# Two layers of attention, gated convolution, spatial gating and gated feed-forward

A Trainium2 kernel in raw Bass, and a series of changes to it. Each change is traced through the code, then its result is given.

The kernel runs two layers over 512 tokens of width 1024 held in `xT`. Weight units arrive through four `raw` buffers; the Activation queue (ACT) rounds each into `w_hi`, the Vector queue (DVE) forms the remainder `w_lo`, and PE multiplies both into four PSUM banks. Inside a layer, `pair` handles two heads at a time: scores in the three `z` banks, softplus and exponentials in `t_s`, and head norms, attention outputs and spatial mixing through the one bank `misc`. Work buffers such as `S0`, `S1`, `S2`, `N0` and `N1` are reused many times. Semaphores with running counts order the engines, and `drain` orders dependent instructions on one engine.

## The inputs

The reference program's inputs, by name, type and shape:

~~~text
x: float32 [1, 512, 1024]
mix_norm_g: float32 [2, 1024]
w_in: float32 [2, 1024, 7168]
b_gate: float32 [2, 3072]
conv_w: float32 [2, 3, 512]
conv_b: float32 [2, 512]
sgu_ln_g: float32 [2, 512]
sgu_ln_b: float32 [2, 512]
sgu_w: float32 [2, 4, 128, 128]
sgu_b: float32 [2, 4, 128]
q_norm_g: float32 [2, 64]
k_norm_g: float32 [2, 64]
w_branch_out: float32 [2, 3, 512, 1024]
w_o: float32 [2, 1024, 1024]
ffn_norm_g: float32 [2, 1024]
w_gate_up: float32 [2, 1024, 5632]
w_down: float32 [2, 2816, 1024]
~~~

## The kernel

This version passes the check below. Parts that the changes do not touch are left out, as marked.

~~~python
from contextlib import ExitStack
import concourse.bass as bass
from concourse import mybir
P = 128
T = 512
NT = T // P
D = 1024
KD = D // P
L = 2
CH = D // 2
KC = CH // P
HD = 64
PAIRS = CH // (2 * HD)
DFF = 2816
KF = DFF // P
PARTS = [(0, 8), (8, 8), (16, 6)]
EPS = 1e-6
MASKED = -1e30
C_B, C_C, C_X, C_U, C_SV, C_Q, C_K, C_V, C_G = [CH * i for i in range(8)] + [8 * CH]
RAW = 4
AHEAD = 3
NK = 2
NB = 4
UP, UA, UM, UO = 10, 8 * 3 + 6, 4 * KD, KD
UF = [2 * n + KD for _, n in PARTS]
B_P, B_A, B_M, B_O = 0, UP, UP + UA, UP + UA + UM
B_F = [B_O + UO, B_O + UO + UF[0], B_O + UO + UF[0] + UF[1]]
UL = B_F[2] + UF[2]
assert UL % RAW == 0
R_GM, R_GF, R_BG, R_CW, R_CB, R_GQ, R_GK, R_G0, NPAR = 0, 8, 16, 40, 52, 56, 57, 58, 66
Z_BLOCKS = [(0, [0]), (1, [1, 3]), (2, [2])]
Z_AT = {0: 0, 1: 0, 3: 384, 2: 0}
S_AT = {0: 0, 1: 512, 3: 896, 2: 1024}
S_COLS = [(0, 512), (512, 512), (1024, 256)]
WARM = 8
M_P, M_PAIR, M_PAIR_LAST = 2, 5, 2
M_SQ, M_SK, M_E0, M_MIX, M_E1 = range(5)
M_LAST_E0, M_LAST_MIX = 0, 1
V_TURN = [2, 3, 0, 1]
M_LAYER = M_P + (PAIRS - 1) * M_PAIR + M_PAIR_LAST + 1
CHAINS = 2 + 2 * PAIRS
F32 = mybir.dt.float32
F32R = mybir.dt.float32r
ALU = mybir.AluOpType
ACT = mybir.ActivationFunctionType
class Units:
    def __init__(self, quad, off=0):
        self.quad, self.off = quad, off
    def count(self, c, credit=0):
        return self.quad * 4 + (self.off + c + 1 + credit)
    def round(self, c, step=1):
        return self.quad * step + ((self.off + c) // 4 + 1) * step
    def slot(self, c):
        return (self.off + c) % 4
# ... lines 55 to 64 left out
def build(nc, x, params, w_units, sgu_ln_g, sgu_ln_b, sgu_w, sgu_b, out):
    ctx = ExitStack()
    with ctx:
        plan = [(nc.sbuf_base + 31) // 32 * 32]
        def sb(name, shape, dt=F32, at=None):
            size = 4
            for n in shape[1:]:
                size *= n
            if at is None:
                at = plan[0]
                plan[0] += (size + 31) // 32 * 32
            t = nc.alloc_sbuf_tensor_at(name, shape, dt, offset=at)
            offsets[name] = at
            return t
        offsets = {}
        def sem(name):
            return ctx.enter_context(nc.semaphore(name))
# ... lines 82 to 111 left out
        QT = sb("QT", [P, T])
        KT = sb("KT", [P, T])
# ... lines 114 to 127 left out
        s_hi = sb("s_hi", [P, 1280], F32R)
        s_lo = sb("s_lo", [P, 1280], F32R)
        mid_hi = sb("mid_hi", [P, 8, T], F32R, at=over)
        mid_lo = sb("mid_lo", [P, 8, T], F32R, at=over + 8 * 4 * T)
        plan[0] = max(plan[0], over + 16 * 4 * T)
        conv_in = sb("conv_in", [P, 2 + T])
        N2 = conv_in[:, 2:2 + T]
        sq_sum, sq_one = S2[:, :], N1[:, :]
        eps = sb("eps", [P, 1])
        rt = sb("rt", [P, NT])
        ln_stats = sb("ln_stats", [P, NT, 6])
        ln_mv = sb("ln_mv", [P, NT, 2])
        ln_v = sb("ln_v", [P, NT])
# ... lines 141 to 145 left out
        bank = [ctx.enter_context(nc.psum_tensor(f"bank{i}", [P, T], F32)) for i in range(NB)]
        z = [ctx.enter_context(nc.psum_tensor(f"z{i}", [P, T], F32)) for i in range(3)]
        misc = ctx.enter_context(nc.psum_tensor("misc", [P, T], F32))
# ... lines 149 to 216 left out
        a_hi = sem("a_hi")
        a_lo = sem("a_lo")
        yc_half_ok = sem("yc_half_ok")
        yc_sum = sem("yc_sum")
        yc_hi_ok = sem("yc_hi_ok")
        yc_ok = sem("yc_ok")
        ya_pre = sem("ya_pre")
        ya_hi_ok = sem("ya_hi_ok")
        ya_ok = sem("ya_ok")
        u_raw = sem("u_raw")
        u_ok = sem("u_ok")
        yb_pre = sem("yb_pre")
        yb_hi_ok = sem("yb_hi_ok")
# ... lines 230 to 242 left out
        def _(sp):
# ... lines 244 to 251 left out
            def load_x(k):
                sp.dma_start(xT[:, k, :], x[:, k, :]).then_inc(x_in[k], 16)
            def load_half(c, half):
                tile = raw[c][:, :, :].rearrange("p k n -> p (k n)")[:, half * T:half * T + T]
                sp.dma_start(tile, first_units[c][:, half, :]).then_inc(raw_full[c] if half else first_in[c], 16)
            for k in range(2 * NK):
                load_x(k)
# ... lines 259 to 265 left out
            for l in range(L):
                pl = places(l)
                for c in range(UP):
                    if l > 0 or c >= RAW:
                        load(pl["P"], c)
                    if l > 0 and c == 3:
                        sp.wait_ge(xg_ok, l * (2 * KD) + KD)
                        sp.dma_start(par[:, :], params[l]).then_inc(par_in, 16)
                    if c == 4:
                        sp.dma_start(ln_g[:, :], sgu_ln_g[l].partition_broadcast(P)).then_inc(ln_in, 16)
# ... lines 276 to 305 left out
        def _(pool):
            def triangle(t, keep, fill, base, mult, step):
                nc.gpsimd.affine_select(out=t, in_=t, compare_op=keep, fill=fill, base=base,
                                        pattern=[[step, P]], channel_multiplier=mult)
# ... lines 310 to 318 left out
            def add_squares(nth):
                pool.wait_ge(sq_one_ok, (nth + 1) * KD + 2)
                nc.gpsimd.tensor_tensor(sq_sum, N0[:, :], N1[:, :], ALU.add).then_inc(sq_added, 2)
                pool.drain()
                for c in range(2, KD):
                    pool.wait_ge(sq_one_ok, (nth + 1) * KD + c + 1)
                    nc.gpsimd.tensor_tensor(sq_sum, sq_sum, (N0, N1)[c % 2][:, :], ALU.add).then_inc(sq_added, 1)
                    pool.drain()
                nc.gpsimd.tensor_copy(sq_hi[:, :], sq_sum)
                pool.drain()
                nc.gpsimd.tensor_tensor(sq_lo[:, :], sq_sum, sq_hi[:, :].bitcast(F32), ALU.subtract).then_inc(sq_ok, 1)
                pool.drain()
            pool.sem_inc(sq_added, 2)
            pool.wait_ge(consts, 1)
            for l in range(L):
                pool.wait_ge(sw_in, l * 16 + 16)
                pool.sem_inc(passed, 1)
                for g in range(KC):
                    last = nc.gpsimd.affine_select(
# ... lines 338 to 340 left out
                pool.drain()
                pool.wait_ge(qk_raw, l * 8 + 1)
                for e in range(2):
                    other = slice(HD * (1 - e), HD * (1 - e) + HD)
                    last = nc.gpsimd.memset(q_lo[other, e, :].bitcast(F32), 0.0)
                last.then_inc(q_zero, 1)
                pool.drain()
                for half in range(2 if l + 1 < L else 1):
                    add_squares(l * 2 + half)
        @block.tensor
        def _(pe):
            mm = nc.tensor.matmul
            def unit(at, c, his, los, dsts=None, kc=KD, k0=0, ready=None, between=None):
                wh, wl = w_hi[at.slot(c)], w_lo[at.slot(c)]
                dsts = dsts or [bank[at.slot(c)]]
# ... lines 356 to 362 left out
                def w_lo_pass(k):
                    return mm(dsts[k // per][:, :], wl[:, k0 + k, :], his[k], start=False, stop=(k % per == per - 1))
# ... lines 365 to 378 left out
            def token_parts(at, c, u, acc):
                wide = lambda t: t[at.slot(c)][:, :, :].rearrange("p k n -> p (k n)")
                wh, wl = wide(w_hi), wide(w_lo)
                def part(n, kk, x, w, first=False, last=False):
                    k = u * NK + kk
                    return mm(acc[n][:, :], x[:, k, n * P:(n + 1) * P], w[:, kk * T:(kk + 1) * T], start=first, stop=last)
                return wh, wl, part
            def token_unit(at, c, u, acc, turn, frees=None, x_count=None, between=None):
                wh, wl, part = token_parts(at, c, u, acc)
                pe.wait_ge(hi_done, at.count(c))
# ... lines 389 to 418 left out
            def turn(dst, src):
                for n in range(4):
                    last = nc.tensor.transpose(dst[:, n * P:(n + 1) * P], src(n), ident)
                return last
            def factors_turned(l):
                pe.wait_ge(chain_done, l * CHAINS + 2)
                turn(bank_rows, lambda n: rstd[:, n * P:(n + 1) * P]).then_inc(rt_turned, 1)
            def scores(h3, j_pairs, e):
                pe.wait_ge(a_exp, h3 + 3)
# ... lines 428 to 450 left out
            def attend(h3, n_misc, v_count, head):
# ... lines 452 to 454 left out
                def value(i):
                    return v_all[:, head, i * P:i * P + P]
                def columns(i):
                    return slice(S_AT[i], S_AT[i] + T - P * i)
# ... lines 459 to 461 left out
                for i in reversed(range(NT)):
                    last = mm(misc[0:HD, P * i:T], value(i)[:, 0:HD], s_lo[:, columns(i)],
                              start=False, stop=(i == 0), skip_group_check=True)
                last.then_inc(misc_done, 1)
            def head_squares(n_misc, nth):
                pe.wait_ge(qk_sq, nth)
                pe.wait_ge(misc_free, n_misc + 1)
                mm(misc[:, :], head_ones[:, :], sq_hi[:, :], start=True, stop=False)
                mm(misc[:, :], head_ones[:, :], sq_lo[:, :], start=False, stop=True).then_inc(misc_done, 1)
            def row_squares(nth, dst):
                pe.wait_ge(sq_ok, nth)
                mm(dst[:, :], neg_ones[:, :], sq_hi[:, :], start=True, stop=False)
                mm(dst[:, :], neg_ones[:, :], sq_lo[:, :], start=False, stop=True).then_inc(sq_done, 1)
            def mix(n_misc, j, l):
# ... lines 476 to 478 left out
                for n in range(NT):
# ... lines 480 to 482 left out
                    last = mm(misc[:, cut], yb_lo[:, j, cut], sw_hi[:, j, :], start=False, stop=True)
                last.then_inc(misc_done, 1)
            def first_token_unit(c):
                at = places(0)["P"]
# ... lines 487 to 506 left out
            for l in range(L):
# ... lines 508 to 526 left out
                def pair(j, last, m0):
                    at = pl["A"](j)
                    h3 = l * 24 + j * 6
                    heads = l * 8 + j * 2
                    pairs = l * PAIRS + j
                    unit(at, 1, xh, xl)
                    unit(at, 2, xh, xl)
                    cumulate(h3, heads)
                    if last:
                        unit(at, 3, xh, xl)
                        scores(h3 + 3, pairs, 1)
                        unit(at, 4, xh, xl)
                        attend(h3, m0 + M_LAST_E0, l + 1, 2 * j)
                        unit(at, 5, xh, xl)
                        mix(m0 + M_LAST_MIX, j, l)
                        return
                    head_squares(m0 + M_SQ, heads + 3)
                    unit(at, 3, xh, xl)
                    head_squares(m0 + M_SK, heads + 4)
                    scores(h3 + 3, pairs, 1)
                    unit(at, 4, xh, xl)
                    attend(h3, m0 + M_E0, l + 1, 2 * j)
                    unit(at, 5, xh, xl)
                    mix(m0 + M_MIX, j, l)
                    unit(at, 6, xh, xl)
                    cumulate(h3 + 3, heads + 1)
                    unit(at, 7, xh, xl)
                    scores(h3 + 6, pairs + 1, 0)
                    unit(pl["A"](j + 1), 0, xh, xl)
                    attend(h3 + 3, m0 + M_E1, l + 1, 2 * j + 1)
# ... lines 557 to 568 left out
                def merge(m, first):
# ... lines 570 to 574 left out
                    if first:
                        attend(l * 24 + 21, m0, l + 1, 2 * PAIRS - 1)
                        pe.wait_ge(ya_ok, l * KC + KC)
                        pe.wait_ge(yb_ok, l * KC + KC)
                    pe.wait_ge(yb_bank_free, l * KD + m + 1)
                    unit(at, 2, abh, abl, [bank[at.slot(2)], bank_yb])
# ... lines 581 to 616 left out
                    def down(i, c):
                        unit(pl["WD"](p, i), c, mh[:n], ml[:n], kc=n, k0=KD - n,
                             ready=(mid_ok, mids + (KD + f0)) if c == 0 else None)
# ... lines 620 to 628 left out
        def _(act):
            af = nc.scalar.activation
            def split_hi(at, c, kc=KD):
                act.wait_ge(raw_full[at.slot(c)], at.round(c, 16))
                af(w_hi[at.slot(c)][:, 0:kc, :], raw[at.slot(c)][:, 0:kc, :], ACT.Copy).then_inc(hi_done, 1)
            def rms_chain(nth, src, count, freed=None):
                act.wait_ge(chain_done, nth + 1)
                op = af(N0[:, :], src[:, :], ACT.Identity, scale=1.0 / count, bias=eps[:, 0:1])
                if freed is not None:
                    op.then_inc(freed, 1)
                act.drain()
                af(N1[:, :], N0[:, :], ACT.Ln)
                act.drain()
                af(N1[:, :], N1[:, :], ACT.Exp, scale=-0.5)
                act.drain()
                af(N2, N1[:, :], ACT.Square).then_inc(chain, 1)
            def xg_round(n_new, c, gain):
                act.wait_ge(x_new, n_new)
                af(xg_hi[:, c, :], xT[:, c, :], ACT.Copy, scale=gain).then_inc(xg_hi_ok, 1)
            def square_one(n_one, c, dst):
                act.wait_ge(sq_added, n_one)
                act.sem_inc(passed, 1)
                af(dst[:, :], xT[:, c, :].rearrange("p a t -> p (a t)"), ACT.Square).then_inc(sq_one_ok, 1)
# ... lines 652 to 657 left out
            def k_round():
                for e in range(2):
                    own = slice(HD * e, HD * e + HD)
                    last = af(k_both[own, e, :], KT[own, :], ACT.Copy)
                last.then_inc(qk_hi, 1)
            def ln_exp_table():
                act.preload_act_table_set("natural_log_exp_and_others")
            def softplus_logs(h3):
                for g, (a, n) in enumerate(S_COLS):
                    act.wait_ge(z_masked, h3 + (g + 1))
                    af(t_s[:, a:a + n], z[g][:, 0:n], ACT.Abs)
                act.drain()
                for g, (a, n) in enumerate(S_COLS):
                    af(t_s[:, a:a + n], t_s[:, a:a + n], ACT.Exp, scale=-1.0)
                act.drain()
                for g, (a, n) in enumerate(S_COLS):
                    af(t_s[:, a:a + n], t_s[:, a:a + n], ACT.Ln, bias=1.0).then_inc(z_ln, 1)
            def softplus_hi(h3):
                for g, (a, n) in enumerate(S_COLS):
                    act.wait_ge(sp_ok, h3 + (g + 1))
                    af(s_hi[:, a:a + n], t_s[:, a:a + n], ACT.Copy).then_inc(sp_hi, 1)
            def fold_halves(h3):
                act.wait_ge(sp_ok, h3 + 3)
                af(fold[0:HD, :], t_s[HD:P, T:1280], ACT.Copy).then_inc(fold_up, 1)
            def fold_round(nth):
                act.wait_ge(fold_sum, nth + 1)
                af(fold_hl[0:HD, :], fold[0:HD, :], ACT.Copy).then_inc(fold_hi, 1)
            def head_square(n_raw, src):
                act.wait_ge(qk_raw, n_raw)
                af(S2[:, :], src[:, :], ACT.Square)
                af(sq_hi[:, :], src[:, :], ACT.Square).then_inc(qk_sq_hi, 1)
            def attention_exp(h3):
                for g, (a, n) in enumerate(S_COLS):
                    act.wait_ge(cum_done, h3 + (g + 1))
                    af(t_s[:, a:a + n], z[g][:, 0:n], ACT.Exp).then_inc(a_exp, 1)
                act.drain()
                for g, (a, n) in enumerate(S_COLS):
                    af(s_hi[:, a:a + n], t_s[:, a:a + n], ACT.Copy).then_inc(a_hi, 1)
            def yc_half(n_misc):
                act.wait_ge(misc_done, n_misc + 1)
                af(N1[0:HD, :], misc[HD:P, :], ACT.Copy).then_inc(yc_half_ok, 1)
            def yc_round(nth, j, e):
                rows = slice(HD * e, HD * e + HD)
                act.wait_ge(yc_sum, nth + 1)
                af(yc_hi[rows, bass.ds(j, 1), :].rearrange("p a t -> p (a t)"), N1[rows, :], ACT.Copy).then_inc(yc_hi_ok, 1)
            def ln_round(l, n):
                act.wait_ge(ln_pre, l * NT + n + 1)
                af(yb_hi[:, :, n * P:(n + 1) * P], (S0, S1)[n % 2][:, :].rearrange("p (g c) -> p g c", g=KC),
                   ACT.Copy).then_inc(ln_hi, 1)
            act.dma_start(par[:, :], params[0]).then_inc(par_in, 16)
            ln_exp_table()
            start = Units(0)
            def scaled_x(k):
                act.wait_ge(x_in[k], 16)
                af(xg_hi[:, k, :], xT[:, k, :], ACT.Copy, scale=par[:, R_G0 + k:R_G0 + k + 1]).then_inc(xg_hi_ok, 1)
            def square_x(k):
                af(gates[:, k, :], xT[:, k, :], ACT.Square).then_inc(sq_one_ok, 1)
            def first_split_hi(c, half):
                ks = slice(4 * half, 4 * half + 4)
                act.wait_ge(raw_full[c] if half else first_in[c], 16)
                af(w_hi[c][:, ks, :], raw[c][:, ks, :], ACT.Copy).then_inc(hi_done if half else first_hi, 1)
            act.wait_ge(par_in, 16)
            for k in range(2 * NK):
                scaled_x(k)
# ... lines 722 to 731 left out
            for l in range(L):
# ... lines 733 to 746 left out
                for n in (3, 0, 1, 2):
                    af(v_tok[:, n, :], sv_acc[n][:, :], ACT.Gelu, scale=rt[:, n:n + 1]
                       ).then_inc(bank_free[3] if n == 3 else sv_kept, 1)
                head_square(l * 8 + 1, QT)
                split_hi(at, 8)
                ln_exp_table()
                act.wait_ge(misc_done, m0 + 1)
                head_square(l * 8 + 2, KT)
                rms_chain(nchain + 1, misc, HD, misc_free)
# ... lines 756 to 765 left out
                af(ln_t[:, :], ln_r[:, :], ACT.Square).then_inc(ln_chain, 1)
                act.wait_ge(misc_done, m0 + 2)
                rms_chain(nchain + 2, misc, HD, misc_free)
                split_hi(at, 10)
# ... lines 770 to 790 left out
                def pair(j, last, m0):
# ... lines 792 to 795 left out
                    def flat(t):
                        return t[:, bass.ds(j, 1), :].rearrange("p a t -> p (a t)")
                    def ya_round():
                        act.wait_ge(ya_pre, pairs + 1)
                        af(flat(ya_hi), S1[:, :], ACT.Copy).then_inc(ya_hi_ok, 1)
                    def gelu_u():
                        act.wait_ge(u_raw, pairs + 1)
                        af(S2[:, :], S2[:, :], ACT.Gelu).then_inc(u_ok, 1)
                    def yb_round():
                        act.wait_ge(yb_pre, pairs + 1)
                        af(flat(yb_hi), N0[:, :], ACT.Copy).then_inc(yb_hi_ok, 1)
                    if not last:
                        head_square(heads + 3, QT)
                    split_hi(at, 3)
                    split_hi(at, 4)
                    if last:
                        split_hi(at, 5)
                        attention_exp(h3)
                        split_hi(at, 6)
                        act.wait_ge(a_lo, h3 + 3)
                        softplus_logs(h3 + 3)
                        yc_half(m0 + M_LAST_E0)
                        fold_halves(h3 + 3)
                        softplus_hi(h3 + 3)
                        yc_round(heads, j, 0)
                        split_hi(at, 7)
                        ya_round()
                        fold_round(heads + 1)
                        gelu_u()
                        split_hi(at, 8)
                        yb_round()
                        ln_exp_table()
                        return
                    nch = l * CHAINS + (j * 2 + 3)
                    split_hi(at, 5)
                    attention_exp(h3)
                    act.wait_ge(misc_done, m0 + M_SQ + 1)
                    head_square(heads + 4, KT)
                    rms_chain(nch, misc, HD, misc_free)
                    split_hi(at, 6)
                    act.wait_ge(qk_nrm, heads + 3)
                    act.wait_ge(misc_done, m0 + M_SK + 1)
                    rms_chain(nch + 1, misc, HD, misc_free)
                    act.wait_ge(a_lo, h3 + 3)
                    softplus_logs(h3 + 3)
                    act.wait_ge(qk_nrm, heads + 4)
# ... lines 842 to 847 left out
                    q_round()
                    split_hi(at, 8)
                    k_round()
                    attention_exp(h3 + 3)
                    split_hi(at, 9)
                    gelu_u()
                    ya_round()
                    split_hi(at, 10)
                    yb_round()
                    ln_exp_table()
                    act.wait_ge(a_lo, h3 + 6)
                    softplus_logs(h3 + 6)
                    yc_half(m0 + M_E1)
                    fold_halves(h3 + 6)
                    yc_round(heads + 1, j, 1)
                    softplus_hi(h3 + 6)
                    fold_round(heads + 2)
                softplus_logs(l * 24)
                fold_halves(l * 24)
                softplus_hi(l * 24)
                fold_round(l * 8)
                ln_round(l, 2)
                ln_round(l, 3)
                for j in range(PAIRS - 1):
                    pair(j, False, m0 + j * M_PAIR)
                m0 = m0 + (PAIRS - 1) * M_PAIR
                pair(PAIRS - 1, True, m0)
                m0 = m0 + M_PAIR_LAST
                act.wait_ge(ya_ok, l * KC + KC)
                act.wait_ge(par_ok, l + 1)
                def merge(m, first):
                    at = pl["M"](m)
                    nm = l * KD + m
                    def sigmoid(s, gate, bias):
                        af(s[:, :], gate, ACT.Sigmoid, bias=par[:, bass.ds(m + (R_BG + bias * KD), 1)]).then_inc(g_sig, 1)
                    split_hi(at, 3, KC)
                    if first:
# ... lines 885 to 899 left out
                    act.wait_ge(merged, nm + 2)
                    af(mid_hi[:, bass.ds(m, 1), :].rearrange("p a t -> p (a t)"), N0[:, :], ACT.Copy).then_inc(mid_hi_ok, 1)
                merge(0, True)
                with act.Fori(1, KD) as m:
# ... lines 904 to 910 left out
                def gate_up(p, i, first=False):
                    at = pl["GU"](p, i)
                    f0 = PARTS[p][0]
                    for c in range(4):
# ... lines 915 to 923 left out
                        if c % 2 == 0:
                            act.wait_ge(silu_in, nf + 1)
                            af(S0[:, :], S0[:, :], ACT.Silu).then_inc(silu_ok, 1)
                        else:
                            act.wait_ge(act_pre, nf + 1)
# ... lines 929 to 950 left out
        def _(dve):
            tt, ts, stt = nc.vector.tensor_tensor, nc.vector.tensor_scalar, nc.vector.scalar_tensor_tensor
            copy = nc.vector.tensor_copy
            def split_lo(at, c, kc=KD):
                dve.wait_ge(hi_done, at.count(c))
                r, h, w = raw[at.slot(c)], w_hi[at.slot(c)], w_lo[at.slot(c)]
                tt(w[:, 0:kc, :], r[:, 0:kc, :], h[:, 0:kc, :].bitcast(F32), ALU.subtract).then_inc(lo_done, 1)
            def scaled(at, c, dst):
                dve.wait_ge(unit_done, at.count(c, RAW))
                return tt(dst, bank[at.slot(c)][:, :], rstd[:, :], ALU.mult).then_inc(bank_free[at.slot(c)], 1)
            def newton(nth, dst):
                dve.wait_ge(chain, nth + 1)
                stt(N2, N0[:, :], -0.5, N2, ALU.mult, ALU.mult)
                dve.drain()
                stt(dst, N2, 1.5, N1[:, :], ALU.add, ALU.mult).then_inc(chain_done, 1)
                dve.drain()
            def causal(h3):
                for g, blocks in Z_BLOCKS:
                    first = [Z_AT[i] // P for i in blocks]
                    dst = z[g][:, :].rearrange("p (b q) -> p b q", q=P)[:, first[0]::(first[-1] - first[0]) or NT, :]
                    dve.wait_ge(z_done, h3 + (g + 1))
                    tt(dst, dst, limit[:, :].rearrange("p (a q) -> p a q", a=1).broadcast_to([P, len(first), P]),
                       ALU.min).then_inc(z_masked, 1)
            def softplus_sum(h3):
                for g, (a, n) in enumerate(S_COLS):
                    dve.wait_ge(z_ln, h3 + (g + 1))
                    stt(t_s[:, a:a + n], z[g][:, 0:n], 0.0, t_s[:, a:a + n], ALU.max, ALU.add).then_inc(sp_ok, 1)
            def softplus_lo(h3):
                for g, (a, n) in enumerate(S_COLS):
                    dve.wait_ge(sp_hi, h3 + (g + 1))
                    tt(s_lo[:, a:a + n], t_s[:, a:a + n], s_hi[:, a:a + n].bitcast(F32), ALU.subtract).then_inc(sp_lo, 1)
            def fold_sums(nth):
                half = slice(0, HD)
                dve.wait_ge(fold_up, nth + 1)
                tt(fold[half, :], fold[half, :], t_s[half, T:1280], ALU.add)
                dve.drain()
                tt(fold[half, 5 * P:], fold[half, 5 * P:], fold[half, 3 * P:4 * P], ALU.add)
                dve.drain()
                tt(fold[half, P:3 * P], fold[half, P:3 * P], fold[half, 4 * P:], ALU.add)
                dve.drain()
                dve.sem_inc(fold_sum, 1)
            def fold_lo(nth):
                half, other = slice(0, HD), slice(HD, P)
                dve.wait_ge(fold_hi, nth + 1)
                tt(fold_hl[other, :], fold[half, :], fold_hl[half, :].bitcast(F32), ALU.subtract).then_inc(suf_ok, 1)
            def square_lo(nth):
                dve.wait_ge(qk_sq_hi, nth + 1)
                tt(sq_lo[:, :], S2[:, :], sq_hi[:, :].bitcast(F32), ALU.subtract).then_inc(qk_sq, 1)
            def attention_lo(h3):
                for g, (a, n) in enumerate(S_COLS):
                    dve.wait_ge(a_hi, h3 + (g + 1))
                    tt(s_lo[:, a:a + n], t_s[:, a:a + n], s_hi[:, a:a + n].bitcast(F32), ALU.subtract).then_inc(a_lo, 1)
            def yc_add(nth, e):
                dve.wait_ge(yc_half_ok, nth + 1)
                tt(N1[HD * e:HD * e + HD, :], N1[0:HD, :], misc[0:HD, :], ALU.add).then_inc(yc_sum, 1)
                dve.drain()
                dve.sem_inc(misc_free, 1)
            def yc_rest(nth, j, e):
                rows = slice(HD * e, HD * e + HD)
                dve.wait_ge(yc_hi_ok, nth + 1)
                flat = lambda t: t[rows, bass.ds(j, 1), :].rearrange("p a t -> p (a t)")
                tt(flat(yc_lo), N1[rows, :], flat(yc_hi).bitcast(F32), ALU.subtract).then_inc(yc_ok, 1)
            def head_norm(nth_chain, s, gain):
                newton(nth_chain, N1[:, :])
                stt(s[:, :], s[:, :], gain, N1[:, :], ALU.mult, ALU.mult).then_inc(qk_nrm, 1)
            def q_rest(n_qk):
                dve.wait_ge(qk_hi, n_qk)
                for e in range(2):
                    own = slice(HD * e, HD * e + HD)
                    last = tt(q_lo[own, e, :], QT[own, :], q_twice[own, e, :].bitcast(F32), ALU.subtract)
                last.then_inc(q_ok, 1)
            def k_rest(n_qk):
                dve.wait_ge(qk_hi, n_qk)
                for e in range(2):
                    own, other = slice(HD * e, HD * e + HD), slice(HD * (1 - e), HD * (1 - e) + HD)
                    last = tt(k_both[other, e, :], KT[own, :], k_both[own, e, :].bitcast(F32), ALU.subtract)
                last.then_inc(k_ok, 1)
# ... lines 1028 to 1039 left out
            dve.wait_ge(ident_ok, 1)
            copy(ident_r[:, :], S2[:, 0:P]).then_inc(ident_in, 1)
            copy(neg_tri[:, :], S0[:, 0:P])
            copy(limit[:, :], S1[:, 0:P])
# ... lines 1044 to 1049 left out
            def rest_of_x(k):
                dve.wait_ge(xg_hi_ok, k + 1)
                stt(xg_lo[:, k, :], xT[:, k, :], par[:, R_G0 + k:R_G0 + k + 1], xg_hi[:, k, :].bitcast(F32),
                    ALU.mult, ALU.subtract).then_inc(xg_ok, 1)
            def first_split_lo(c, half):
                ks = slice(4 * half, 4 * half + 4)
                dve.wait_ge(hi_done if half else first_hi, c + 1)
                tt(w_lo[c][:, ks, :], raw[c][:, ks, :], w_hi[c][:, ks, :].bitcast(F32), ALU.subtract
                   ).then_inc(lo_done if half else first_lo, 1)
            dve.wait_ge(par_in, 16)
            for k in range(2 * NK):
                rest_of_x(k)
# ... lines 1062 to 1067 left out
            def squares_added(dst, a, b, n_squares):
                dve.wait_ge(sq_one_ok, n_squares)
                tt(dst, a, b, ALU.add)
                dve.drain()
# ... lines 1072 to 1080 left out
            for l in range(L):
# ... lines 1082 to 1084 left out
                nchain = l * CHAINS
                def layer_norm(n):
                    e = (S0, S1)[n % 2]
                    if n >= 2:
                        dve.drain()
                    stt(e[:, :], v_tok[:, n, :], ln_mv[:, n, 0:1], ln_g[:, :], ALU.subtract, ALU.mult)
                    dve.drain()
                    stt(e[:, :], e[:, :], ln_rstd[:, n:n + 1], ln_b[:, :], ALU.mult, ALU.add).then_inc(ln_pre, 1)
                def layer_norm_lo(n):
                    dve.wait_ge(ln_hi, l * 4 + n + 1)
                    tt(yb_lo[:, :, n * P:(n + 1) * P], (S0, S1)[n % 2][:, :].rearrange("p (g c) -> p g c", g=KC),
                       yb_hi[:, :, n * P:(n + 1) * P].bitcast(F32), ALU.subtract).then_inc(ln_ok, 1)
# ... lines 1097 to 1106 left out
                dve.sem_inc(rt_ok, 1)
                dve.wait_ge(par_in, l * 16 + 16)
                ts(par[:, R_GQ:R_GQ + 1], par[:, R_GQ:R_GQ + 1], HD ** -0.5, None, ALU.mult)
                dve.drain()
# ... lines 1111 to 1144 left out
                def values_rest(turn):
                    n = V_TURN[turn]
                    dve.wait_ge(v_hi_ok, l * NT + turn + 1)
                    stt(v_all[:, :, n * P + HD:(n + 1) * P], bank[n][:, :].rearrange("p (h d) -> p h d", d=HD),
                        rt[:, n:n + 1], v_all[:, :, n * P:n * P + HD].bitcast(F32), ALU.mult, ALU.subtract
                        ).then_inc(bank_free[n], 1)
                values_rest(0)
                split_lo(at, 11)
                values_rest(1)
                values_rest(2)
                split_lo(at, 12)
                values_rest(3)
                dve.drain()
                dve.sem_inc(v_ok, 1)
                dve.wait_ge(sw_hi_ok, l + 1)
                tt(sw_lo[:, :, :], sw_raw[:, :, :], sw_hi[:, :, :].bitcast(F32), ALU.subtract).then_inc(sw_ok, 1)
                layer_norm_lo(0)
                causal(l * 24)
                layer_norm_lo(1)
                layer_norm(2)
                layer_norm(3)
                m0 = m0 + M_P
                def pair(j, last, m0):
                    at = pl["A"](j)
                    h3 = l * 24 + j * 6
                    heads = l * 8 + j * 2
                    pairs = l * PAIRS + j
                    j1 = bass.ds(j, 1)
                    def flat(t):
                        return t[:, j1, :].rearrange("p a t -> p (a t)")
                    def tap(k):
                        return par[:, bass.ds(j + (R_CW + 4 * k), 1)]
                    def convolution():
                        dve.drain()
                        tt(conv_in[:, 2:2 + T], S1[:, :], S2[:, :], ALU.mult)
                        dve.drain()
                        ts(S1[:, :], conv_in[:, 2:2 + T], tap(2), par[:, bass.ds(j + R_CB, 1)], ALU.mult, ALU.add)
                        dve.drain()
                        stt(S1[:, :], conv_in[:, 1:1 + T], tap(1), S1[:, :], ALU.mult, ALU.add)
                        dve.drain()
                        stt(S1[:, :], conv_in[:, 0:T], tap(0), S1[:, :], ALU.mult, ALU.add)
                        dve.drain()
                        tt(S1[:, :], S1[:, :], S0[:, :], ALU.mult).then_inc(ya_pre, 1)
                    def ya_rest():
                        dve.wait_ge(ya_hi_ok, pairs + 1)
                        tt(flat(ya_lo), S1[:, :], flat(ya_hi).bitcast(F32), ALU.subtract).then_inc(ya_ok, 1)
                    def yb_rest():
                        dve.wait_ge(yb_hi_ok, pairs + 1)
                        tt(flat(yb_lo), N0[:, :], flat(yb_hi).bitcast(F32), ALU.subtract).then_inc(yb_ok, 1)
                    if last:
                        scaled(at, 1, S0[:, :])
                        softplus_lo(h3)
                        fold_lo(heads)
                        split_lo(at, 3)
                        split_lo(at, 4)
                        scaled(at, 2, S1[:, :])
                        split_lo(at, 5)
                        attention_lo(h3)
                        scaled(at, 3, S2[:, :])
                        split_lo(at, 6)
                        causal(h3 + 3)
                        convolution()
                        softplus_sum(h3 + 3)
                        yc_add(heads, 0)
                        fold_sums(heads + 1)
                        softplus_lo(h3 + 3)
                        yc_rest(heads, j, 0)
                        scaled(at, 4, S2[:, :])
                        dve.drain()
                        dve.sem_inc(u_raw, 1)
                        split_lo(at, 7)
                        ya_rest()
                        fold_lo(heads + 1)
                        mixed(m0 + M_LAST_MIX, j1)
                        with_u(pairs)
                        split_lo(at, 8)
                        yb_rest()
                        return
                    scaled(at, 1, QT[:, :])
                    dve.drain()
                    dve.sem_inc(qk_raw, 1)
                    softplus_lo(h3)
                    fold_lo(heads)
                    square_lo(l * 8 + j * 2 + 2)
                    split_lo(at, 3)
                    split_lo(at, 4)
                    dve.wait_ge(k_ok, pairs + 1)
                    scaled(at, 2, KT[:, :])
                    dve.drain()
                    dve.sem_inc(qk_raw, 1)
                    split_lo(at, 5)
                    attention_lo(h3)
                    square_lo(l * 8 + (j * 2 + 3))
                    nch = l * CHAINS + (j * 2 + 3)
                    head_norm(nch, QT, par[:, R_GQ:R_GQ + 1])
                    scaled(at, 3, S0[:, :])
                    split_lo(at, 6)
                    causal(h3 + 3)
                    head_norm(nch + 1, KT, par[:, R_GK:R_GK + 1])
                    softplus_sum(h3 + 3)
                    yc_add(heads, 0)
                    fold_sums(heads + 1)
                    scaled(at, 4, S1[:, :])
                    softplus_lo(h3 + 3)
                    yc_rest(heads, j, 0)
                    split_lo(at, 7)
                    fold_lo(heads + 1)
                    q_rest(heads + 3)
                    scaled(at, 5, S2[:, :])
                    split_lo(at, 8)
                    k_rest(heads + 4)
                    convolution()
                    mixed(m0 + M_MIX, j1)
                    split_lo(at, 9)
                    scaled(at, 6, S2[:, :])
                    dve.drain()
                    dve.sem_inc(u_raw, 1)
                    attention_lo(h3 + 3)
                    with_u(pairs)
                    ya_rest()
                    scaled(at, 7, flat(gates))
                    split_lo(at, 10)
                    causal(h3 + 6)
                    yb_rest()
                    scaled(pl["A"](j + 1), 0, gates[:, KC + j + 1, :])
                    softplus_sum(h3 + 6)
                    yc_add(heads + 1, 1)
                    fold_sums(heads + 2)
                    yc_rest(heads + 1, j, 1)
                def mixed(n_misc, j1):
                    dve.wait_ge(misc_done, n_misc + 1)
                    b = sgu_bias[:, j1, :].broadcast_to([P, NT, P])
                    tt(N0[:, :].rearrange("p (n t) -> p n t", n=NT), misc[:, :].rearrange("p (n t) -> p n t", n=NT),
                       b, ALU.add).then_inc(misc_free, 1)
                def with_u(pairs):
                    dve.drain()
                    dve.wait_ge(u_ok, pairs + 1)
                    tt(N0[:, :], N0[:, :], S2[:, :], ALU.mult).then_inc(yb_pre, 1)
                softplus_sum(l * 24)
                fold_sums(l * 8)
                scaled(pl["A"](0), 0, gates[:, KC, :])
                layer_norm_lo(2)
                layer_norm_lo(3)
                for j in range(PAIRS - 1):
                    pair(j, False, m0 + j * M_PAIR)
                m0 = m0 + (PAIRS - 1) * M_PAIR
                pair(PAIRS - 1, True, m0)
                m0 = m0 + M_PAIR_LAST
                def merge(m, first):
# ... lines 1294 to 1314 left out
                    dve.wait_ge(unit_done, at.count(2, RAW))
                    tt(N0[:, :], bank[at.slot(2)][:, :], S0[:, :], ALU.mult).then_inc(bank_free[at.slot(2)], 1)
                    tt(N1[:, :], bank_yb[:, :], S1[:, :], ALU.mult).then_inc(yb_bank_free, 1)
                    dve.drain()
                    tt(N0[:, :], N0[:, :], N1[:, :], ALU.add)
# ... lines 1320 to 1322 left out
                    dve.wait_ge(unit_done, at.count(3, RAW))
                    tt(N1[:, :], bank[at.slot(3)][:, :], S2[:, :], ALU.mult).then_inc(bank_free[at.slot(3)], 1)
                    dve.drain()
                    tt(N0[:, :], N0[:, :], N1[:, :], ALU.add).then_inc(merged, 1)
# ... lines 1327 to 1331 left out
                with dve.Fori(1, KD) as m:
                    merge(m, False)
                def renew(at, c, i, prep, gain_row=0, news=0, final=False, between=None):
                    dve.wait_ge(unit_done, at.count(c, RAW))
                    xc = bass.ds(i * 4 + c, 1)
# ... lines 1337 to 1356 left out
                def gate_up(p, i, first=False):
                    at = pl["GU"](p, i)
                    f0 = PARTS[p][0]
                    for c in range(4):
# ... lines 1361 to 1371 left out
                        else:
                            scaled(at, c, S1[:, :])
                            dve.drain()
                            dve.wait_ge(silu_ok, nf + 1)
                            tt(N0[:, :], S0[:, :], S1[:, :], ALU.mult).then_inc(act_pre, 1)
                            dve.wait_ge(mid_hi_ok, l * (KD + KF) + (KD + f0) + f + 1)
                            tt(mid_lo[:, f1, :].rearrange("p a t -> p (a t)"), N0[:, :],
# ... lines 1379 to 1409 left out
def kernel(**inputs):
# ... lines 1411 to 1413 left out
    def column(v):
        return np.reshape(v, (-1, P))
    f = {n: np.asarray(v) for n, v in inputs.items()}
    units = []
    def add(w, c0, r0=0, kc=KD):
        block = w[r0 * P:(r0 + kc) * P, c0:c0 + P].reshape(kc, P, P).transpose(1, 0, 2).reshape(P, kc * P)
        units.append(np.pad(block, ((0, 0), (0, (KD - kc) * P))))
    def add_wide(w, c0):
        for k in range(0, KD, NK):
            block = w[k * P:(k + NK) * P, c0:c0 + CH].reshape(NK, P, CH).transpose(1, 0, 2)
            units.append(block.reshape(P, NK * CH))
# ... lines 1425 to 1448 left out
    params = [np.concatenate([column(f["mix_norm_g"][1 - l]), column(f["ffn_norm_g"][l]), column(f["b_gate"][l]),
                              column(f["conv_w"][l]), column(f["conv_b"][l]),
                              column(np.tile(f["q_norm_g"][l], 2)), column(np.tile(f["k_norm_g"][l], 2)),
# ... lines 1452 to 1463 left out
    for name, v in given.items():
        a = np.ascontiguousarray(v)
        arrays[f"in_{name}"] = a
        args.append(nc.dram_tensor(f"in_{name}", a.shape, mybir.dt.from_np(a.dtype), kind="ExternalInput").ap())
    out = nc.dram_tensor("out_x", (P, KD, T), F32, kind="ExternalOutput").ap()
# ... lines 1469 to 1473 left out
~~~

## The check

Each version is built for the chip and then run in the instruction-level simulator with its race detector on. The run must end, and the outputs must be finite and agree with the reference within bounds. A version can fail by a data race (a PSUM bank conflict among them), a semaphore race, a deadlock, NaN or inf, wrong values, a read of memory that it has not written, or a refusal by the build. The simulator fills memory that was never written with NaN and refuses most reads of bytes that still belong to an earlier tile.

## Change 1, to the kernel above

~~~diff
--- before.py
+++ after.py
@@ -686,10 +686,12 @@
                 act.wait_ge(qk_raw, n_raw)
                 af(S2[:, :], src[:, :], ACT.Square)
                 af(sq_hi[:, :], src[:, :], ACT.Square).then_inc(qk_sq_hi, 1)
-            def attention_exp(h3):
+            def attention_exp(h3, between=None):
                 for g, (a, n) in enumerate(S_COLS):
                     act.wait_ge(cum_done, h3 + (g + 1))
                     af(t_s[:, a:a + n], z[g][:, 0:n], ACT.Exp).then_inc(a_exp, 1)
+                if between:
+                    between()
                 act.drain()
                 for g, (a, n) in enumerate(S_COLS):
                     af(s_hi[:, a:a + n], t_s[:, a:a + n], ACT.Copy).then_inc(a_hi, 1)
@@ -806,6 +808,8 @@
                         af(flat(yb_hi), N0[:, :], ACT.Copy).then_inc(yb_hi_ok, 1)
                     if not last:
                         head_square(heads + 3, QT)
+                    if j == 0:
+                        ln_round(l, 2)
                     split_hi(at, 3)
                     split_hi(at, 4)
                     if last:
@@ -828,10 +832,13 @@
                         return
                     nch = l * CHAINS + (j * 2 + 3)
                     split_hi(at, 5)
-                    attention_exp(h3)
-                    act.wait_ge(misc_done, m0 + M_SQ + 1)
-                    head_square(heads + 4, KT)
+                    def key_squares():
+                        act.wait_ge(misc_done, m0 + M_SQ + 1)
+                        head_square(heads + 4, KT)
+                    attention_exp(h3, key_squares)
                     rms_chain(nch, misc, HD, misc_free)
+                    if j == 0:
+                        ln_round(l, 3)
                     split_hi(at, 6)
                     act.wait_ge(qk_nrm, heads + 3)
                     act.wait_ge(misc_done, m0 + M_SK + 1)
@@ -866,8 +873,6 @@
                 fold_halves(l * 24)
                 softplus_hi(l * 24)
                 fold_round(l * 8)
-                ln_round(l, 2)
-                ln_round(l, 3)
                 for j in range(PAIRS - 1):
                     pair(j, False, m0 + j * M_PAIR)
                 m0 = m0 + (PAIRS - 1) * M_PAIR
@@ -1152,6 +1157,7 @@
                 split_lo(at, 11)
                 values_rest(1)
                 values_rest(2)
+                causal(l * 24)
                 split_lo(at, 12)
                 values_rest(3)
                 dve.drain()
@@ -1159,10 +1165,7 @@
                 dve.wait_ge(sw_hi_ok, l + 1)
                 tt(sw_lo[:, :, :], sw_raw[:, :, :], sw_hi[:, :, :].bitcast(F32), ALU.subtract).then_inc(sw_ok, 1)
                 layer_norm_lo(0)
-                causal(l * 24)
                 layer_norm_lo(1)
-                layer_norm(2)
-                layer_norm(3)
                 m0 = m0 + M_P
                 def pair(j, last, m0):
                     at = pl["A"](j)
@@ -1191,10 +1194,13 @@
                     def yb_rest():
                         dve.wait_ge(yb_hi_ok, pairs + 1)
                         tt(flat(yb_lo), N0[:, :], flat(yb_hi).bitcast(F32), ALU.subtract).then_inc(yb_ok, 1)
+                    def yc_before():
+                        yc_rest(heads - 1, j - 1, 1)
                     if last:
                         scaled(at, 1, S0[:, :])
                         softplus_lo(h3)
                         fold_lo(heads)
+                        yc_before()
                         split_lo(at, 3)
                         split_lo(at, 4)
                         scaled(at, 2, S1[:, :])
@@ -1223,9 +1229,15 @@
                     scaled(at, 1, QT[:, :])
                     dve.drain()
                     dve.sem_inc(qk_raw, 1)
-                    softplus_lo(h3)
-                    fold_lo(heads)
-                    square_lo(l * 8 + j * 2 + 2)
+                    if j == 0:
+                        scaled(at, 0, gates[:, KC, :])
+                        layer_norm(2)
+                        square_lo(l * 8 + 2)
+                    else:
+                        softplus_lo(h3)
+                        fold_lo(heads)
+                        square_lo(l * 8 + j * 2 + 2)
+                        yc_before()
                     split_lo(at, 3)
                     split_lo(at, 4)
                     dve.wait_ge(k_ok, pairs + 1)
@@ -1233,10 +1245,15 @@
                     dve.drain()
                     dve.sem_inc(qk_raw, 1)
                     split_lo(at, 5)
+                    square_lo(l * 8 + (j * 2 + 3))
                     attention_lo(h3)
-                    square_lo(l * 8 + (j * 2 + 3))
+                    if j == 0:
+                        layer_norm_lo(2)
+                        layer_norm(3)
                     nch = l * CHAINS + (j * 2 + 3)
                     head_norm(nch, QT, par[:, R_GQ:R_GQ + 1])
+                    if j == 0:
+                        layer_norm_lo(3)
                     scaled(at, 3, S0[:, :])
                     split_lo(at, 6)
                     causal(h3 + 3)
@@ -1270,7 +1287,6 @@
                     softplus_sum(h3 + 6)
                     yc_add(heads + 1, 1)
                     fold_sums(heads + 2)
-                    yc_rest(heads + 1, j, 1)
                 def mixed(n_misc, j1):
                     dve.wait_ge(misc_done, n_misc + 1)
                     b = sgu_bias[:, j1, :].broadcast_to([P, NT, P])
@@ -1282,9 +1298,8 @@
                     tt(N0[:, :], N0[:, :], S2[:, :], ALU.mult).then_inc(yb_pre, 1)
                 softplus_sum(l * 24)
                 fold_sums(l * 8)
-                scaled(pl["A"](0), 0, gates[:, KC, :])
-                layer_norm_lo(2)
-                layer_norm_lo(3)
+                softplus_lo(l * 24)
+                fold_lo(l * 8)
                 for j in range(PAIRS - 1):
                     pair(j, False, m0 + j * M_PAIR)
                 m0 = m0 + (PAIRS - 1) * M_PAIR
~~~

This change moves the last two layer-norm blocks into the first pair, delays the odd head's yc_rest into the next pair, issues causal earlier, and runs key_squares inside attention_exp. Two things are to be checked: whether N1 keeps the odd head's rows until yc_before has read them, and whether square_lo before attention_lo, with key_squares before a_hi, leaves no cycle of waits.

`yc_add(heads + 1, 1)` leaves the odd head in `N1` rows 64 to 127. The next pair's `yc_before` calls `yc_rest(heads - 1, j - 1, 1)`; `heads` grows by 2 per pair, so count and column are that same head's. The next writer of those rows is ACT's `rms_chain(nch, misc, HD, misc_free)`. ACT reaches it behind `head_square(heads + 4, KT)`, which waits for `qk_raw` at `heads + 4`, and DVE raises that after `yc_before`, `scaled(at, 2, KT[:, :])` and `dve.drain()`. In the last pair `yc_half` and `yc_add(heads, 0)` write rows 0 to 63 only. The rows survive until read.

`key_squares` waits for `misc_done` from `head_squares(m0 + M_SQ, heads + 3)`, fed by the pair's earlier `square_lo`, and for that `qk_raw`. DVE issues that `square_lo` and raises that `qk_raw` before `square_lo(l * 8 + (j * 2 + 3))`. ACT then raises `qk_sq_hi` and after it `a_hi`; DVE awaits them in that order, so nothing circles. `ln_round(l, 3)` needs `layer_norm(3)`, which DVE issues after `attention_lo(h3)`, whose `a_hi` ACT has already given.

Verdict: it passes the check.

Result: the version passed the check.

## Change 2, on top of change 1

~~~diff
--- before.py
+++ after.py
@@ -1157,7 +1157,6 @@
                 split_lo(at, 11)
                 values_rest(1)
                 values_rest(2)
-                causal(l * 24)
                 split_lo(at, 12)
                 values_rest(3)
                 dve.drain()
@@ -1165,7 +1164,10 @@
                 dve.wait_ge(sw_hi_ok, l + 1)
                 tt(sw_lo[:, :, :], sw_raw[:, :, :], sw_hi[:, :, :].bitcast(F32), ALU.subtract).then_inc(sw_ok, 1)
                 layer_norm_lo(0)
+                causal(l * 24)
                 layer_norm_lo(1)
+                layer_norm(2)
+                layer_norm(3)
                 m0 = m0 + M_P
                 def pair(j, last, m0):
                     at = pl["A"](j)
~~~

This change moves causal(l * 24) to between layer_norm_lo(0) and layer_norm_lo(1), and adds calls of layer_norm(2) and layer_norm(3) after them. Two things are to be checked: whether ln_pre's increments per layer match ln_round's waits, with S0 and S1 unwritten while ln_round reads them, and whether causal at its new place masks z before any engine needs z_masked, without a cycle of waits.

`layer_norm(2)` and `layer_norm(3)` now run before the pairs, and `pair` still calls both under `if j == 0`. In layer 0, `layer_norm_lo(1)` has seen `ln_hi` at 2, so `ln_pre` is at least 2; the early calls take it to 4. `ln_round(l, 2)` waits for 3 and is satisfied by the early call. ACT issues it right behind `head_square(heads + 3, QT)`, and it reads `S0`.

DVE releases that `head_square` with `dve.sem_inc(qk_raw, 1)`, then issues `scaled(at, 0, gates[:, KC, :])` and the second `layer_norm(2)`, whose first `stt` writes `S0`. Its latest wait on ACT is `fold_hi` in `fold_lo(l * 8)`, raised before the `head_square`. The `dve.drain()` covers DVE alone, and the wait on `ln_hi` at 3 stands later, in `layer_norm_lo(2)`. Write and read are unordered. The second `layer_norm(3)` does the same to `S1`, but DVE comes to it later.

`causal(l * 24)` waits for `z_done` and raises `z_masked`, on which `softplus_logs(l * 24)` waits; that masking is ordered. The race on `S0` remains.

Verdict: it fails with a data race.

Result: the version failed with a data race.

~~~text
RaceCondition: Single-core race (core 0)
WRITE(S0_82) without proper synchronization with prior op READ(S0_82) which is Activation instruction #86, but this WRITE is only synchronized with Activation instructions through #83.
Prior Instruction I-6840 : ACT Activation wait:S[ln_pre]>=3 out=[dt.float32r@yb_hi_73_set+256:[[2048, 128], [512, 4], [1, 128]]] in=[dt.float32@S0_82_set:[[512, 128], [1, 512]], 0, 1, 0] func=ActivationFunctionType.Copy  update:S[ln_hi]++1
[cut]
~~~

## Change 3, on top of change 1

~~~diff
--- before.py
+++ after.py
@@ -690,8 +690,6 @@
                 for g, (a, n) in enumerate(S_COLS):
                     act.wait_ge(cum_done, h3 + (g + 1))
                     af(t_s[:, a:a + n], z[g][:, 0:n], ACT.Exp).then_inc(a_exp, 1)
-                if between:
-                    between()
                 act.drain()
                 for g, (a, n) in enumerate(S_COLS):
                     af(s_hi[:, a:a + n], t_s[:, a:a + n], ACT.Copy).then_inc(a_hi, 1)
~~~

This change removes from attention_exp the lines that call its between argument, while the pair still passes key_squares to it. Two things are to be checked: whether qk_sq_hi still reaches the count for which square_lo waits on the key's squares, and whether rms_chain(nch, misc, HD, misc_free) reads misc only after a wait on the misc_done of head_squares for the query.

`key_squares` is defined and passed, but `attention_exp` no longer calls `between`, so `head_square(heads + 4, KT)` is never issued. Before pair 1 of layer 0 `qk_sq_hi` receives one increment each from `head_square(l * 8 + 1, QT)`, `head_square(l * 8 + 2, KT)` and pair 0's `head_square(heads + 3, QT)`: 3. DVE's `square_lo(l * 8 + (j * 2 + 3))` needs 4. Behind it waits `layer_norm(3)`, for which ACT's `ln_round(l, 3)` waits, ahead of any further `head_square`; that circle is closed. ACT, however, issues `rms_chain` before `ln_round(l, 3)`.

`rms_chain(nch, misc, HD, misc_free)` waits only for `chain_done` at 4, a count reached before this pair's first `newton`, and then reads all of `misc`. The wait `act.wait_ge(misc_done, m0 + M_SQ + 1)` went with `key_squares`. ACT's last wait on PE is `cum_done`, for `cumulate(h3, heads)`, which PE issues ahead of `head_squares(m0 + M_SQ, heads + 3)`. The two matmuls into `misc` and ACT's read of that bank are unordered. The Trainium skill's page "PSUM — Partial Sum Buffer" states that such accesses collide and are not arbitrated.

Verdict: it fails with a data race.

Result: the version failed with a data race.

~~~text
PsumBankConflict: PSUM bank conflict (core 0): Activation READ(misc) and the earlier PE WRITE(misc) both use PSUM bank 7, partitions 0-31, and nothing orders them: the earlier instruction is PE instruction #349 and engine Activation is only synchronized with PE instructions through #347. Two engines may not access one 2048-byte PSUM bank within the same 32-partition quadrant at the same time, reads included and whether or not their bytes overlap (here partitions 0-127 on PE and 0-127 on Activation): the bank is one single-ported RAM per partition and the hardware does not arbitrate. On trn2 the NEFF runs to completion and NRT reports TRAINIUM_NC_ERROR_TYPE_PSUM_COLLISION (NRT_EXEC_COMPLETED_WITH_ERR, code 1004), a colliding read can return corrupted data and a colliding Activation or DVE write is mostly dropped; measured for every pairing of a PE write, an Activation read or write and a DVE read or write in one block, clean across quadrants and across banks. Order the two with a semaphore wait, or put them on different banks. (neuron-cc's scheduler fences such pairs, in a pass concourse does not run; Tile serializes the accesses to each PSUM bank.)
[cut]
~~~
